# Two hybrid attention layers, then a conformer-style attention, convolution and feed-forward block

A Trainium2 kernel in Tile, and a series of changes to it. Each change is traced through the code, then its result is given.

The kernel keeps the activations `x` for 256 tokens in SBUF and streams weights by `SY.dma_start` into `raw` tiles. `split` cuts each tile into an F32R high part and a remainder, and `products` adds three matmuls per `k` into an `mm` bank, sixteen `k` steps per projection. `proj_last` holds a whole weight chunk in `xs`, `kb`, `whi` and `wlo` tiles so that the first token half can be normalised while the second is still multiplied. `proj_first` runs all high-part matmuls while the pieces of an `Rms` arrive, and defers the `lo` subtractions of `s` 2 to 7 behind `pre.last[1]`. Tile orders reads and writes and hands out slots at the first write, and `pin` holds chosen TensorE instructions in program order.

## The inputs

The reference program's inputs, by name, type and shape:

~~~text
x: float32 [1, 256, 2048]
mem: float32 [1, 256, 2048]
w_in: float32 [2, 2048, 8278]
b_forget: float32 [2, 6]
w_mem_kv: float32 [2, 2048, 1024]
w_out: float32 [2, 2048, 2048]
ln_gain: float32 [2, 2048]
ln_bias: float32 [2, 2048]
g_mix_pre_2: float32 [1, 2048]
w_in_2: float32 [1, 2048, 5120]
b_glu_2: float32 [1, 2048]
w_dw_2: float32 [1, 31, 1024]
b_dw_2: float32 [1, 1024]
ln_conv_g_2: float32 [1, 1024]
ln_conv_b_2: float32 [1, 1024]
w_out_2: float32 [1, 2048, 2048]
g_mix_post_2: float32 [1, 2048]
g_ffn_pre_2: float32 [1, 2048]
w_ff1_2: float32 [1, 2048, 8192]
w_ff2_2: float32 [1, 8192, 2048]
g_ffn_post_2: float32 [1, 2048]
~~~

## The kernel

This version passes the check below.

~~~python
import math
from contextlib import ExitStack, nullcontext
import numpy as np
import concourse.bass as bass
import concourse.tile as tile
from concourse import mybir
from concourse._compat import with_exitstack
F32 = mybir.dt.float32
F32R = mybir.dt.float32r
AF = mybir.ActivationFunctionType
ALU = mybir.AluOpType
AX = mybir.AxisListType
P = 128
S = 256
D = 2048
KT = 16
HD = 128
ALPHA = 4.0 ** 0.25
NEG = -1e30
KS = 2
NSUB = KT // KS
HP = 300
NW = 3
NKB = 10
TAPS = 31
CN = 1536
@with_exitstack
def hybrid_then_conformer(
    ctx, tc, x_tok, x_t, mem_t, w_small, w_in, w_kv, w_out, b_fg, ln_g, ln_b,
    w_in2, w_out2, w_ff1, w_ff2, b_glu, g_post, g_fpost,
    gvec, cvec, consts, out,
):
    nc = tc.nc
    V, A, T, SY = nc.vector, nc.scalar, nc.tensor, nc.sync
    one = ctx.enter_context(tc.tile_pool(name="one", bufs=1))
    pool = ctx.enter_context(tc.tile_pool(name="work", bufs=2))
    psum = ctx.enter_context(tc.tile_pool(name="psum", bufs=2, space=bass.MemoryType.PSUM))
    def sb(tag, shape, bufs, dt=F32):
        return pool.tile(shape, dt, name=tag, tag=tag, bufs=bufs)
    def ps(tag, bufs):
        return psum.tile([P, 512], F32, name=tag, tag=tag, bufs=bufs)
    def mm_ps():
        return ps("mm", 4)
    def sc_ps():
        return ps("sc", 2)
    def tp_ps():
        return ps("tp", 2)
    cst = one.tile([P, CN], F32, name="cst")
    mask = cst[:, 0:384]
    dist = cst[:, 384:768]
    ident = cst[:, 768:896]
    tri = cst[:, 896:1024]
    cos128 = cst[:, 1024:1152].rearrange("p (t d) -> p t d", t=2)
    sin128 = cst[:, 1152:1280].rearrange("p (t d) -> p t d", t=2)
    cos64 = cst[:, 1280:1344].rearrange("p (t d) -> p t d", t=2)
    sin64 = cst[:, 1344:1408].rearrange("p (t d) -> p t d", t=2)
    ones = cst[:, 1408:1536]
    RNG = ((0, 128), (128, 384))
    background = []
    def run_background(n):
        for _ in range(n):
            if background:
                background.pop(0)()
    eps = one.tile([P, 2], F32, name="eps")
    V.memset(eps[:, 0:1], 1e-5)
    V.memset(eps[:, 1:2], 1e-6)
    def split(src, hi, lo, ahead=(0, 0)):
        with tc.high_priority(ahead[0]):
            A.copy(hi, src)
        with tc.high_priority(ahead[1]):
            V.tensor_tensor(lo, src, hi.bitcast(F32), op=ALU.subtract)
    def load(dst, src):
        tc.keep_in_program_order(SY.dma_start(dst, src))
    def load_group(src, g, tag, bufs):
        raw = sb("raw", [P, 4, S], 4)
        SY.dma_start(raw, src[:, g * 4:(g + 1) * 4, :])
        grp = new_group(tag, bufs)
        split(raw, *grp, (HP, HP))
        return grp
    def load_t(src, tag, bufs):
        return [load_group(src, g, tag, bufs) for g in range(4)]
    floor = []
    def load_w(w, s, tags, ahead=(HP, HP)):
        raw = sb("raw", [P, KS, 512], 4)
        SY.dma_start(raw, w[:, s * KS:(s + 1) * KS, :])
        (ht, hn), (lt, ln) = tags
        hi = sb(ht, [P, KS, 512], hn, F32R)
        lo = sb(lt, [P, KS, 512], ln, F32R)
        with tc.issue_after(floor[-1]) if floor else nullcontext():
            split(raw, hi, lo, ahead)
        return hi, lo
    W_TAGS = (("whi", NW), ("wlo", NW))
    X_TAGS = (("xs", 8), ("xs", 8))
    K_TAGS = (("kb", NKB), ("kb", NKB))
    LAST = [X_TAGS] * 4 + [K_TAGS] + [W_TAGS] * 3
    V_TAGS = (("v", 4), ("v", 4))
    FIRST = [V_TAGS] * 2 + [K_TAGS] * 3 + [W_TAGS] * 3
    def pin(ins):
        tc.keep_in_program_order(ins)
    def products(o, xs, t, k, hi, lo, pinned=False):
        xh, xl = xs
        ts = slice(t * P, (t + 1) * P)
        a = T.matmul(o, xh[:, k % 4, ts], hi, start=(k == 0), stop=False)
        if pinned:
            pin(a)
        T.matmul(o, xh[:, k % 4, ts], lo, start=False, stop=False)
        T.matmul(o, xl[:, k % 4, ts], hi, start=False, stop=(k == KT - 1))
    def proj(xg, w, done, per_sub=0, fetch=None, subs=range(NSUB), pss=None):
        if pss is None:
            pss = [mm_ps(), mm_ps()]
        for s in subs:
            if fetch is not None and s % 2 == 0:
                xg.append(fetch(s // 2))
            hi, lo = load_w(w, s, W_TAGS)
            for kk in range(KS):
                k = s * KS + kk
                for t in range(2):
                    products(pss[t], xg[k // 4], t, k, hi[:, kk, :], lo[:, kk, :])
            run_background(per_sub)
        if s == NSUB - 1:
            for t in range(2):
                done(t, pss[t])
        return pss
    def preload_sqrt():
        r = sb("sm", [P, 1], 8)
        tc.keep_in_program_order(A.activation(r, eps[:, 0:1], AF.Sqrt))
    def proj_last(xg, w, done, mid=None):
        ws = [load_w(w, s, LAST[s]) for s in range(NSUB)]
        preload_sqrt()
        at = {7: 0, 9: 1, 12: 2, 14: 3} if mid else {}
        for t in range(2):
            o = mm_ps()
            for k in range(KT):
                hi, lo = ws[k // KS]
                products(o, xg[k // 4], t, k, hi[:, k % KS, :], lo[:, k % KS, :], mid and t == 1)
                if t == 1 and k in at:
                    mid(0, at[k])
            done(t, o)
    def proj_first(pre, w, done):
        xg = pre.groups
        ws = []
        for s in range(NSUB):
            if s < 2:
                ws.append(load_w(w, s, FIRST[s]))
            else:
                raw = sb("raw", [P, KS, 512], 4) if s < 6 else sb("kb", [P, KS, 512], NKB)
                SY.dma_start(raw, w[:, s * KS:(s + 1) * KS, :])
                (ht, hn), (lt, ln) = FIRST[s]
                hi = sb(ht, [P, KS, 512], hn, F32R)
                lo = sb(lt, [P, KS, 512], ln, F32R)
                with tc.high_priority(HP):
                    A.copy(hi, raw)
                ws.append((hi, lo, raw))
        pss = [mm_ps(), mm_ps()]
        def hi_part(t, ks):
            ts = slice(t * P, (t + 1) * P)
            for k in ks:
                xh, xl = xg[k // 4]
                hi = ws[k // KS][0][:, k % KS, :]
                pin(T.matmul(pss[t], xh[:, k % 4, ts], hi, start=(k == 0), stop=False))
                T.matmul(pss[t], xl[:, k % 4, ts], hi, start=False, stop=False)
        hi_part(0, range(14))
        pre.piece(1, 0)
        hi_part(0, range(14, 16))
        pre.piece(1, 1)
        hi_part(1, range(4))
        pre.piece(1, 2)
        hi_part(1, range(4, 8))
        pre.piece(1, 3)
        hi_part(1, range(8, 16))
        with tc.issue_after(pre.last[1]):
            for hi, lo, raw in ws[2:]:
                floor.append(V.tensor_tensor(lo, raw, hi.bitcast(F32), op=ALU.subtract).ins)
        for t in range(2):
            ts = slice(t * P, (t + 1) * P)
            for k in range(KT):
                a = T.matmul(pss[t], xg[k // 4][0][:, k % 4, ts], ws[k // KS][1][:, k % KS, :],
                             start=False, stop=(k == KT - 1))
                pin(a)
            done(t, pss[t])
    def proj_small(xg, w, n, done):
        ws = []
        for s in range(2):
            raw = sb("raw", [P, 8, 128], 4)
            SY.dma_start(raw[:, :, :n], w[:, s * 8:(s + 1) * 8, :])
            hi = sb("whi", [P, 8, 128], NW, F32R)
            lo = sb("wlo", [P, 8, 128], NW, F32R)
            split(raw[:, :, :n], hi[:, :, :n], lo[:, :, :n], (HP, HP))
            ws.append((hi, lo))
        o = mm_ps()[:n, 0:S]
        for k in range(KT):
            hi, lo = ws[k // 8]
            xh, xl = xg[k // 4]
            wh, wl = hi[:, k % 8, :n], lo[:, k % 8, :n]
            T.matmul(o, wh, xh[:, k % 4, :], start=(k == 0), stop=False)
            T.matmul(o, wh, xl[:, k % 4, :], start=False, stop=False)
            T.matmul(o, wl, xh[:, k % 4, :], start=False, stop=(k == KT - 1))
        done(o)
    def transpose4(src, n=4, pinned=False):
        pt = tp_ps()
        for j in range(n):
            a = T.transpose(pt[:, j * P:(j + 1) * P], src[:, j * P:(j + 1) * P], ident)
            if pinned:
                pin(a)
        return pt
    def to_split(src, grp, t):
        pt = transpose4(src)
        hi, lo = grp
        ts = slice(t * P, (t + 1) * P)
        v = pt.rearrange("p (k c) -> p k c", k=4)
        A.copy(hi[:, :, ts], v)
        V.tensor_tensor(lo[:, :, ts], v, hi[:, :, ts].bitcast(F32), op=ALU.subtract)
    def to_split_scaled(src, grp, t, g):
        pt = transpose4(src, pinned=True)
        hi, lo = grp
        ts = slice(t * P, (t + 1) * P)
        for c in range(4):
            v = pt[:, c * P:(c + 1) * P]
            gc = g[:, c:c + 1]
            a = A.mul(hi[:, c, ts], v, gc)
            b = V.scalar_tensor_tensor(lo[:, c, ts], v, gc, hi[:, c, ts].bitcast(F32),
                                       op0=ALU.mult, op1=ALU.subtract)
        return a.ins, b.ins
    def new_group(tag, bufs):
        return (sb(tag, [P, 4, S], bufs, F32R), sb(tag, [P, 4, S], bufs, F32R))
    def head_tiles(src_tok, dst, t, scales):
        pt = transpose4(src_tok)
        v = pt.rearrange("p (k c) -> p k c", k=4)
        ts = slice(t * P, (t + 1) * P)
        for a, b, sc in scales:
            if sc is None:
                A.copy(dst[:, a:b, ts], v[:, a:b, :])
            else:
                A.mul(dst[:, a:b, ts], v[:, a:b, :], sc)
    def kb_tile():
        return sb("kb", [P, 4, S], NKB)
    SCALE = HD ** -0.5
    def rope(src, dst, cos, sin, t, nh, half):
        sv = src.rearrange("p (h two d) -> p h two d", h=nh, two=2)
        dv = dst.rearrange("p (h two d) -> p h two d", h=nh, two=2)
        x1, x2 = sv[:, :, 0, :], sv[:, :, 1, :]
        shp = [P, nh, half]
        cb = cos[:, t:t + 1, :].to_broadcast(shp)
        sbc = sin[:, t:t + 1, :].to_broadcast(shp)
        a = sb("rt", [P, 256], 4)
        b = sb("rt", [P, 256], 4)
        av = a[:, :nh * half].rearrange("p (h d) -> p h d", h=nh)
        bv = b[:, :nh * half].rearrange("p (h d) -> p h d", h=nh)
        V.tensor_tensor(av, x1, cb, op=ALU.mult)
        V.tensor_tensor(bv, x2, sbc, op=ALU.mult)
        V.tensor_tensor(dv[:, :, 0, :], av, bv, op=ALU.subtract)
        c = sb("rt", [P, 256], 4)
        d = sb("rt", [P, 256], 4)
        cv = c[:, :nh * half].rearrange("p (h d) -> p h d", h=nh)
        dv2 = d[:, :nh * half].rearrange("p (h d) -> p h d", h=nh)
        V.tensor_tensor(cv, x2, cb, op=ALU.mult)
        V.tensor_tensor(dv2, x1, sbc, op=ALU.mult)
        V.tensor_tensor(dv[:, :, 1, :], cv, dv2, op=ALU.add)
    def attention(qT, kT, v, bias, causal, emit):
        sp = sc_ps()
        if causal:
            rng = RNG
            T.matmul(sp[:, 0:128], qT[:, 0:128], kT[:, 0:128], start=True, stop=True)
            T.matmul(sp[:, 128:384], qT[:, 128:256], kT, start=True, stop=True)
        else:
            rng = ((0, 256), (256, 512))
            for t in range(2):
                T.matmul(sp[:, t * 256:(t + 1) * 256], qT[:, t * P:(t + 1) * P], kT, start=True, stop=True)
        if bias is None:
            s = sp
        else:
            s = sb("s", [P, 384], 3)
            bias(s, sp)
        nmx = sb("nmx", [P, 2], 3)
        p = sb("p", [P, 512], 2)
        for t in range(2):
            a, b = rng[t]
            V.tensor_reduce(nmx[:, t:t + 1], s[:, a:b], AX.X, ALU.max, negate=True)
            A.activation(p[:, a:b], s[:, a:b], AF.Exp, bias=nmx[:, t:t + 1])
        nb = 3 if causal else 4
        pt = transpose4(p, nb)
        pT = sb("pT", [P, 512], 2)
        A.copy(pT[:, :nb * P], pt[:, :nb * P])
        po = tp_ps()
        blocks = ((0,), (1, 2)) if causal else ((0, 1), (2, 3))
        for t in range(2):
            bl = blocks[t]
            for i, j in enumerate(bl):
                T.matmul(po[:, t * 256:t * 256 + 129], pT[:, j * P:(j + 1) * P], v[:, i, :],
                         start=(i == 0), stop=(i == len(bl) - 1))
        pv = po.rearrange("p (t c) -> p t c", t=2)
        rec = sb("rec", [P, 2], 3)
        V.reciprocal(rec, pv[:, :, 128])
        for t in range(2):
            emit(t, pv[:, t, 0:128], rec[:, t:t + 1])
    def v_tile(row_scale=None):
        vt = sb("v", [P, 2, 4, 129], 4)
        V.memset(vt[:, :, :, 128:129], 1.0)
        def fill(t, ps_):
            src = ps_.rearrange("p (h d) -> p h d", h=4)
            if row_scale is None:
                A.copy(vt[:, t, :, 0:128], src)
            else:
                A.mul(vt[:, t, :, 0:128], src, row_scale[t])
        return vt, fill
    def row512(src):
        g = sb("gb", [P, 512], 2)
        load(g, src.to_broadcast([P, 512]))
        return g
    def rstd_of(v, e, scale, tag="sm", bufs=8):
        r = sb(tag, [P, 1], bufs)
        A.activation(r, v, AF.Sqrt, bias=eps[:, e:e + 1], scale=scale)
        V.reciprocal(r, r)
        return r
    x = one.tile([P, 2, D], F32, name="x")
    cv = one.tile([P, 8, TAPS + 3], F32, name="cv")
    bfg = one.tile([P, 2, 6], F32, name="bfg")
    gv = one.tile([P, 2, KT], F32, name="gv")
    def qk_done(grp, scales, roped=False, row_scale=None):
        def f(t, pss):
            tok = sb("tok", [P, 512], 4)
            if row_scale is not None:
                A.mul(tok, pss, row_scale[t])
            elif roped:
                rope(pss, tok, cos128, sin128, t, 4, 64)
            else:
                A.copy(tok, pss)
            head_tiles(tok, grp, t, scales)
        return f
    def mem_proj(l, first):
        mk = kb_tile()
        mv, fill = v_tile()
        mg = []
        def fetch(g):
            if first and g == 2:
                load(cst, consts)
            return load_group(mem_t, g, *(("xs", 8) if first else ("kb", NKB)))
        proj(mg, w_kv[l, 0], qk_done(mk, ((0, 4, None),)), fetch=fetch)
        proj(mg, w_kv[l, 1], fill)
        return mk, mv
    def hybrid(l, xg, mem):
        score = sb("score", [P, 384], 1)
        biasd = sb("biasd", [P, 384], 1)
        c = sb("c", [P, 2, 6], 1)
        iw = sb("iw", [P, 2, 16], 1)
        ikT = sb("ikT", [P, S], 1)
        def small_done(pss):
            z = sb("fl", [P, 2, 6], 8)
            raw = sb("tok", [P, 512], 4)
            A.copy(raw[0:86, 0:S], pss[0:86, 0:S])
            for t in range(2):
                ts = slice(t * P, (t + 1) * P)
                pt = tp_ps()
                T.transpose(pt[:, 0:86], raw[0:86, ts], ident[0:86, 0:86])
                ik = sb("tok", [P, 512], 4)
                rope(pt[:, 0:64], ik[:, 0:64], cos64, sin64, t, 1, 32)
                V.tensor_copy(ik[:, 64:128], ik[:, 0:64])
                V.tensor_scalar(iw[:, t, :], pt[:, 64:80], 0.03125, None, op0=ALU.mult)
                V.tensor_tensor(z[:, t, :], pt[:, 80:86], bfg[:, l, :], op=ALU.add)
                pt2 = transpose4(ik, 1)
                A.copy(ikT[:, ts], pt2[:, 0:P])
            na = sb("fl", [P, 2, 6], 8)
            V.tensor_scalar(na, z, -1.0, None, op0=ALU.mult)
            V.tensor_tensor(na, na, z, op=ALU.min)
            e = sb("fl", [P, 2, 6], 8)
            A.activation(e, na, AF.Exp)
            u = sb("fl", [P, 2, 6], 8)
            V.tensor_scalar(u, e, 1.0, None, op0=ALU.add)
            ln = sb("fl", [P, 2, 6], 8)
            A.activation(ln, u, AF.Ln)
            r = sb("fl", [P, 2, 6], 8)
            V.reciprocal(r, u)
            V.tensor_scalar(u, u, 1.0, None, op0=ALU.subtract)
            V.tensor_tensor(e, e, u, op=ALU.subtract)
            V.tensor_tensor(e, e, r, op=ALU.mult)
            V.tensor_tensor(ln, ln, e, op=ALU.add)
            V.tensor_scalar(z, z, 0.0, None, op0=ALU.min)
            V.tensor_tensor(z, z, ln, op=ALU.subtract)
            cp = tp_ps()
            T.matmul(cp[:, 0:6], tri, z[:, 0, :], start=True, stop=True)
            T.matmul(cp[:, 8:14], ones, z[:, 0, :], start=True, stop=False)
            T.matmul(cp[:, 8:14], tri, z[:, 1, :], start=False, stop=True)
            for t in range(2):
                V.tensor_copy(c[:, t, :], cp[:, t * 8:t * 8 + 6])
        proj_small(xg, w_small[l], 86, small_done)
        V.tensor_copy(score, mask)
        def index_scores(j, qt):
            for h in range(8):
                hh = j * 8 + h
                rows = slice((h % 2) * 64, (h % 2) * 64 + 64)
                sp = sc_ps()
                q = qt[rows, h // 2, :]
                T.matmul(sp[:, 0:128], q[:, 0:128], ikT[rows, 0:128], start=True, stop=True)
                T.matmul(sp[:, 128:384], q[:, 128:256], ikT[rows, :], start=True, stop=True)
                rl = sb("s", [P, 384], 3)
                A.activation(rl, sp[:, 0:384], AF.Relu)
                for t in range(2):
                    a, b = RNG[t]
                    V.scalar_tensor_tensor(score[:, a:b], rl[:, a:b], iw[:, t, hh:hh + 1],
                                           score[:, a:b], op0=ALU.mult, op1=ALU.add)
        def select():
            for t in range(2):
                a, b = RNG[t]
                for _ in range(8):
                    m8 = sb("m8", [P, 8], 2)
                    V.max(m8, score[:, a:b])
                    V.match_replace(score[:, a:b], m8, score[:, a:b], -3e38)
            V.tensor_scalar(biasd, score, -2e38, NEG, op0=ALU.is_gt, op1=ALU.mult)
            V.tensor_tensor(biasd, biasd, mask, op=ALU.add)
        for j in range(2):
            qt = kb_tile()
            def iq_done(t, pss, qt=qt):
                tok = sb("tok", [P, 512], 4)
                rope(pss, tok, cos64, sin64, t, 8, 32)
                head_tiles(tok, qt, t, ((0, 4, None),))
            proj(xg, w_in[l, j], iq_done)
            index_scores(j, qt)
        select()
        o = sb("big", [P, 2, D], 1)
        def store_o(col):
            def emit(t, pv, rec):
                V.tensor_scalar(o[:, t, col:col + 128], pv, rec, None, op0=ALU.mult)
            return emit
        mq = kb_tile()
        proj(xg, w_in[l, 2], qk_done(mq, ((0, 4, SCALE),)))
        for h in range(4):
            attention(mq[:, h, :], mem[0][:, h, :], mem[1][:, :, h, :], None, False, store_o(1536 + h * 128))
        if l == 0:
            load(x, x_tok)
            load(cv, cvec)
            load(gv, gvec)
        QK = (((0, 4, SCALE),), ((0, 4, None),), ((0, 2, SCALE), (2, 4, None)))
        def q_of(st, h):
            return st[0][:, h, :] if h < 4 else st[2][:, h - 4, :]
        def k_of(st, h):
            return st[1][:, h, :] if h < 4 else st[2][:, h - 2, :]
        dqk = [kb_tile() for _ in range(3)]
        for j in range(3):
            proj(xg, w_in[l, 3 + j], qk_done(dqk[j], QK[j], True))
        def dsa_head(h, v):
            def bias(s, sp):
                V.tensor_tensor(s, sp[:, 0:384], biasd, op=ALU.add)
            attention(q_of(dqk, h), k_of(dqk, h), v, bias, True, store_o(768 + h * 128))
        vt = [None] * 3
        for j in range(3):
            vt[j], fill = v_tile()
            proj(xg, w_in[l, 6 + j], fill)
            if j < 2:
                for h in range(4 * j, min(4 * j + 4, 6)):
                    dsa_head(h, vt[j][:, :, h % 4, :])
        def fox_head(h):
            v = vt[1][:, :, 2 + h, :] if h < 2 else vt[2][:, :, h - 2, :]
            cp = tp_ps()
            for t in range(2):
                T.matmul(cp[:, t * P:(t + 1) * P], c[:, t, h:h + 1].to_broadcast([P, P]), ident,
                         start=True, stop=True)
            nck = sb("nck", [P, 384], 2)
            V.tensor_tensor(nck[:, 0:128], mask[:, 0:128], cp[:, 0:128], op=ALU.subtract)
            V.tensor_tensor(nck[:, 128:384], mask[:, 128:384], cp[:, 0:256], op=ALU.subtract)
            def bias(s, sp):
                for t in range(2):
                    a, b = RNG[t]
                    V.scalar_tensor_tensor(s[:, a:b], nck[:, a:b], c[:, t, h:h + 1], sp[:, a:b],
                                           op0=ALU.add, op1=ALU.add)
            attention(q_of(fqk, h), k_of(fqk, h), v, bias, True, store_o(h * 128))
        fqk = [kb_tile() for _ in range(3)]
        for j in range(3):
            proj(xg, w_in[l, 9 + j], qk_done(fqk[j], QK[j]))
            for h in ((), range(4), range(4, 6))[j]:
                fox_head(h)
        yg = []
        for j in range(4):
            grp = new_group("kb", NKB)
            def gate_done(t, pss, j=j, grp=grp):
                tok = sb("tok", [P, 512], 4)
                A.activation(tok, pss, AF.Silu)
                V.tensor_tensor(tok, tok, o[:, t, j * 512:(j + 1) * 512], op=ALU.mult)
                to_split(tok, grp, t)
            proj(xg, w_in[l, 12 + j], gate_done)
            yg.append(grp)
        gain = sb("big", [P, 2, D], 1)
        load(gain[:, 0, :], ln_g[l:l + 1, :].to_broadcast([P, D]))
        load(gain[:, 1, :], ln_b[l:l + 1, :].to_broadcast([P, D]))
        st = sb("st", [P, 2, 4, 6], 1)
        def out_done(n):
            def f(t, pss):
                z = x[:, t, n * 512:(n + 1) * 512]
                V.scalar_tensor_tensor(z, z, ALPHA, pss, op0=ALU.mult, op1=ALU.add)
                V.bn_stats(st[:, t, n, :], z)
                if n == 3:
                    norm(t)
            return f
        def norm(t):
            mv = sb("mv", [P, 2], 2)
            V.bn_aggr(mv, st[:, t, :, :])
            rs = rstd_of(mv[:, 1:2], 0, 1.0)
            for n in range(4):
                sl = slice(n * 512, (n + 1) * 512)
                z = x[:, t, sl]
                V.scalar_tensor_tensor(z, z, mv[:, 0:1], gain[:, 0, sl], op0=ALU.subtract, op1=ALU.mult)
                V.scalar_tensor_tensor(z, z, rs, gain[:, 1, sl], op0=ALU.mult, op1=ALU.add)
                after(t, n)
        for n in range(3):
            proj(yg, w_out[l, n], out_done(n))
        if l == 0:
            groups = [new_group("xs", 8) for _ in range(4)]
            def after(t, n):
                to_split(x[:, t, n * 512:(n + 1) * 512], groups[n], t)
            preload_sqrt()
            proj(yg, w_out[l, 3], out_done(3))
            return groups
        pre = Rms(0)
        def after(t, n):
            pass
        proj_last(yg, w_out[l, 3], out_done(3), pre.piece)
        return pre
    class Rms:
        def __init__(self, i):
            self.gain = gv[:, i, :]
            self.groups = []
            self.ss = sb("ss", [P, 2, 4], 2)
            self.rs = [None] * 2
        def piece(self, t, n):
            if t == 0:
                self.groups.append(new_group("xs", 8))
            src = x[:, t, n * 512:(n + 1) * 512]
            last = to_split_scaled(src, self.groups[n], t, self.gain[:, n * 4:(n + 1) * 4])
            if n == 3:
                self.last = last
                with tc.issue_after(last[0]):
                    for m in range(4):
                        sq_piece(self.ss, x[:, t, m * 512:(m + 1) * 512], t, m)
                self.rs[t] = rms_scale(self.ss, t, "rs", 4)
    def rms_scale(ss, t, tag="sm", bufs=8):
        v = sb("sm", [P, 1], 8)
        V.tensor_reduce(v, ss[:, t, :], AX.X, ALU.add)
        return rstd_of(v, 1, 1.0 / D, tag, bufs)
    def sq_piece(ss, src, t, n):
        j = sb("tok", [P, 512], 4)
        A.activation(j, src, AF.Square, accum_out=ss[:, t, n:n + 1])
    m0 = mem_proj(0, True)
    load(bfg, b_fg)
    xg = load_t(x_t, "xs", 8)
    xg = hybrid(0, xg, m0)
    m1 = mem_proj(1, False)
    pre = hybrid(1, xg, m1)
    ag, rs_in = pre.groups, pre.rs
    NP = 30
    QK2 = (((0, 4, SCALE),), ((0, 4, None),))
    hT = sb("big", [P, 8, NP + S], 1)
    V.memset(hT[:, :, 0:NP], 0.0)
    ct = [sb("v", [P, 1024], 4) for _ in range(2)]
    def conv_group(g):
        acc = sb("rt", [P, S], 4)
        def tap(i):
            def f():
                src = hT[:, g, i:i + S]
                if i == 0:
                    V.tensor_scalar(acc, src, cv[:, g, 0:1], cv[:, g, TAPS:TAPS + 1],
                                    op0=ALU.mult, op1=ALU.add)
                else:
                    V.scalar_tensor_tensor(acc, src, cv[:, g, i:i + 1], acc, op0=ALU.mult, op1=ALU.add)
            return f
        for i in range(TAPS):
            background.append(tap(i))
        def back():
            pt = tp_ps()
            for t in range(2):
                T.transpose(pt[:, t * P:(t + 1) * P], acc[:, t * P:(t + 1) * P], ident)
            for t in range(2):
                A.copy(ct[t][:, g * P:(g + 1) * P], pt[:, t * P:(t + 1) * P])
        background.append(back)
    def u_done(j):
        gb = row512(b_glu[:, j * 512:(j + 1) * 512])
        def f(t, pss):
            u = sb("tok", [P, 512], 4)
            V.scalar_tensor_tensor(u, pss, rs_in[t], gb, op0=ALU.mult, op1=ALU.add)
            A.activation(u[:, 256:512], u[:, 256:512], AF.Sigmoid)
            V.tensor_tensor(u[:, 0:256], u[:, 0:256], u[:, 256:512], op=ALU.mult)
            pt = transpose4(u, 2)
            A.copy(hT[:, 2 * j:2 * j + 2, NP + t * P:NP + (t + 1) * P],
                   pt[:, 0:256].rearrange("p (c t) -> p c t", c=2))
            if t == 1:
                conv_group(2 * j)
                conv_group(2 * j + 1)
        return f
    proj_first(pre, w_in2[0], u_done(0))
    for j in range(1, 4):
        proj(ag, w_in2[j], u_done(j), per_sub=4)
    yg = []
    for j in range(2):
        qs, ks = kb_tile(), kb_tile()
        proj(ag, w_in2[4 + 3 * j], qk_done(qs, QK2[0], row_scale=rs_in), per_sub=4)
        proj(ag, w_in2[5 + 3 * j], qk_done(ks, QK2[1], row_scale=rs_in), per_sub=4)
        vt, fill = v_tile(rs_in)
        proj(ag, w_in2[6 + 3 * j], fill, per_sub=4)
        grp = new_group("kb", NKB)
        y = [sb("tok", [P, 512], 4) for _ in range(2)]
        for h in range(4):
            slope = 2.0 ** (-8.0 * (j * 4 + h + 1) / 8)
            def bias(s, sp):
                V.scalar_tensor_tensor(s, dist, slope, sp[:, 0:384], op0=ALU.mult, op1=ALU.add)
            def emit(t, pv, rec):
                A.mul(y[t][:, h * P:(h + 1) * P], pv, rec)
            attention(qs[:, h, :], ks[:, h, :], vt[:, :, h, :], bias, True, emit)
        for t in range(2):
            to_split(y[t], grp, t)
        yg.append(grp)
    half = [proj(yg, w_out2[n], None, per_sub=4, subs=range(2)) for n in range(2)]
    for n in range(2):
        proj(yg, w_out2[n], None, per_sub=4, subs=range(2, 4), pss=half[n])
    run_background(len(background))
    st = sb("st", [P, 2, 4, 6], 1)
    cg = [new_group("kb", NKB) for _ in range(2)]
    for t in range(2):
        for i in range(2):
            V.bn_stats(st[:, t, i, :], ct[t][:, i * 512:(i + 1) * 512])
        mv = sb("mv", [P, 2], 2)
        V.bn_aggr(mv, st[:, t, 0:2, :])
        rs = rstd_of(mv[:, 1:2], 0, 1.0)
        for i in range(2):
            z = sb("tok", [P, 512], 4)
            V.tensor_scalar(z, ct[t][:, i * 512:(i + 1) * 512], mv[:, 0:1], rs, op0=ALU.subtract, op1=ALU.mult)
            pt = transpose4(z)
            y = sb("tok", [P, 512], 4)
            for c in range(4):
                g = i * 4 + c
                A.activation(y[:, c * P:(c + 1) * P], pt[:, c * P:(c + 1) * P], AF.Silu,
                             scale=cv[:, g, TAPS + 1:TAPS + 2], bias=cv[:, g, TAPS + 2:TAPS + 3])
            ts = slice(t * P, (t + 1) * P)
            split(y.rearrange("p (k c) -> p k c", k=4), cg[i][0][:, :, ts], cg[i][1][:, :, ts])
    yg += cg
    mg = sb("big", [P, 2, D], 1)
    ss = sb("ss", [P, 2, 4], 2)
    def out2_done(n):
        g = row512(g_post[:, n * 512:(n + 1) * 512])
        def f(t, pss):
            sq_piece(ss, pss, t, n)
            V.tensor_tensor(mg[:, t, n * 512:(n + 1) * 512], pss, g, op=ALU.mult)
            if n == 3:
                rs = rms_scale(ss, t)
                for m in range(4):
                    z = x[:, t, m * 512:(m + 1) * 512]
                    V.scalar_tensor_tensor(z, mg[:, t, m * 512:(m + 1) * 512], rs, z,
                                           op0=ALU.mult, op1=ALU.add)
        return f
    for n in range(2):
        proj(yg, w_out2[n], out2_done(n), subs=range(4, NSUB), pss=half[n])
    proj(yg, w_out2[2], out2_done(2))
    ffn = Rms(1)
    proj_last(yg, w_out2[3], out2_done(3), ffn.piece)
    fg = ffn.groups
    acc = sb("big", [P, 2, D], 1)
    fss = sb("ss", [P, 2, 4], 2)
    for r in range(4):
        hg = []
        for j in range(4):
            grp = new_group("kb", NKB)
            def ff1_done(t, pss):
                tok = sb("tok", [P, 512], 4)
                A.activation(tok, pss, AF.Relu, scale=ffn.rs[t])
                V.tensor_tensor(tok, tok, tok, op=ALU.mult)
                to_split(tok, grp, t)
            if r == 0 and j == 0:
                proj_first(ffn, w_ff1[0], ff1_done)
            else:
                proj(fg, w_ff1[r * 4 + j], ff1_done)
            hg.append(grp)
        def ff2_done(n):
            if r == 3:
                g = row512(g_fpost[:, n * 512:(n + 1) * 512])
            def f(t, pss):
                a = acc[:, t, n * 512:(n + 1) * 512]
                if r == 0:
                    A.copy(a, pss)
                else:
                    V.tensor_tensor(a, a, pss, op=ALU.add)
                if r == 3:
                    sq_piece(fss, a, t, n)
                    V.tensor_tensor(a, a, g, op=ALU.mult)
                    if n == 3:
                        finish(t)
            return f
        def finish(t):
            rs = rms_scale(fss, t)
            for m in range(4):
                z = x[:, t, m * 512:(m + 1) * 512]
                V.scalar_tensor_tensor(z, acc[:, t, m * 512:(m + 1) * 512], rs, z,
                                       op0=ALU.mult, op1=ALU.add)
                SY.dma_start(out[:, t, m * 512:(m + 1) * 512], z)
        for n in range(4):
            if r == 3 and n == 3:
                proj_last(hg, w_ff2[r, n], ff2_done(n))
            else:
                proj(hg, w_ff2[r, n], ff2_done(n))
def _chunks(w, cols=None):
    w = np.asarray(w)
    if cols is not None:
        w = w[:, cols]
    k, n = w.shape
    return np.ascontiguousarray(w.reshape(k // P, P, n // 512, 512).transpose(2, 1, 0, 3))
def _constants():
    q = np.arange(P)[:, None]
    m0 = np.arange(128)[None, :] <= q
    m1 = np.arange(256)[None, :] <= q + 128
    causal = np.concatenate([m0, m1], 1)
    mask = np.where(causal, 0.0, NEG)
    d = np.concatenate([np.arange(128)[None, :] - q, np.arange(256)[None, :] - (q + 128)], 1)
    dist = np.where(causal, d, -1e33)
    ident = np.eye(P)
    tri = (np.arange(P)[:, None] <= np.arange(P)[None, :]).astype(np.float32)
    def rope(half):
        inv = np.float32(10000.0) ** (-np.arange(half, dtype=np.float32) / np.float32(half))
        ang = np.arange(S, dtype=np.float32)[:, None] * inv.astype(np.float32)[None, :]
        lay = lambda a: a.reshape(2, P, half).transpose(1, 0, 2).reshape(P, 2 * half)
        return lay(np.cos(ang)), lay(np.sin(ang))
    c128, s128 = rope(64)
    c64, s64 = rope(32)
    return np.concatenate(
        [mask, dist, ident, tri, c128, s128, c64, s64, np.ones((P, P))], 1).astype(np.float32)
def _layout(inp):
    f = {k: np.asarray(v) for k, v in inp.items()}
    off = np.cumsum([0, 768, 768, 768, 768, 6, 768, 768, 768, 768, 1024, 64, 16, 512, 512])
    fq, fk, fv, fgt, fl, dq, dk, dv, dg, iq, ik, iw, mq, mg = [
        np.arange(off[i], off[i + 1]) for i in range(14)]
    cat = np.concatenate
    cols = cat([iq, mq, dq[:512], dk[:512], dq[512:], dk[512:], dv, fv,
                fq[:512], fk[:512], fq[512:], fk[512:], fgt, dg, mg])
    small = cat([ik, iw, fl])
    tok = lambda a: np.ascontiguousarray(a[0].reshape(2, P, D).transpose(1, 0, 2))
    tr = lambda a: np.ascontiguousarray(a[0].T.reshape(KT, P, S).transpose(1, 0, 2))
    w_in = f["w_in"]
    a = np.arange
    uc = cat([cat([3072 + 256 * j + a(256), 4096 + 256 * j + a(256)]) for j in range(4)])
    qkv = cat([cat([b * 1024 + 512 * j + a(512) for b in range(3)]) for j in range(2)])
    gcol = uc - 3072
    per = lambda v: np.ascontiguousarray(v.reshape(-1, 8, P).transpose(2, 1, 0))
    cvec = cat([per(f["w_dw_2"][0]), per(f["b_dw_2"]), per(f["ln_conv_g_2"]), per(f["ln_conv_b_2"])], 2)
    gvec = np.stack([f[n][0].reshape(KT, P).T for n in ("g_mix_pre_2", "g_ffn_pre_2")], 1)
    ff2 = f["w_ff2_2"][0].reshape(4, D, D)
    return [
        tok(f["x"]), tr(f["x"]), tr(f["mem"]),
        np.stack([w_in[l][:, small].reshape(KT, P, 86).transpose(1, 0, 2) for l in range(2)]),
        np.stack([_chunks(w_in[l], cols) for l in range(2)]),
        np.stack([_chunks(f["w_mem_kv"][l]) for l in range(2)]),
        np.stack([_chunks(f["w_out"][l]) for l in range(2)]),
        np.ascontiguousarray(np.broadcast_to(f["b_forget"][None], (P, 2, 6))),
        f["ln_gain"], f["ln_bias"],
        _chunks(f["w_in_2"][0], cat([uc, qkv])),
        _chunks(f["w_out_2"][0]),
        _chunks(f["w_ff1_2"][0]),
        np.stack([_chunks(ff2[r]) for r in range(4)]),
        f["b_glu_2"][:, gcol],
        f["g_mix_post_2"], f["g_ffn_post_2"], gvec,
        cvec, _constants(),
    ]
def kernel(**inputs):
    import concourse.bacc as _bacc
    from concourse.bass_utils import run_bass_kernel_spmd as _run
    nc = _bacc.Bacc("TRN2", target_bir_lowering=False, num_devices=1)
    arrays, args = {}, []
    for i, a in enumerate(_layout(inputs)):
        a = np.ascontiguousarray(a)
        name = f"in_{i}_dram"
        arrays[name] = a
        args.append(nc.dram_tensor(name, a.shape, mybir.dt.from_np(a.dtype), kind="ExternalInput").ap())
    args.append(nc.dram_tensor("out_0_dram", (P, 2, D), F32, kind="ExternalOutput").ap())
    with tile.TileContext(nc, schedule_with_timeline_sim=True) as tc:
        hybrid_then_conformer(tc, *args)
    r = _run(nc, [arrays], core_ids=[0])
    got = np.asarray(r.results[0]["out_0_dram"])
    return np.ascontiguousarray(got.transpose(1, 0, 2)).reshape(1, S, D)
~~~

## The check

Each version is built for the chip and then run in the instruction-level simulator with its race detector on. The run must end, and the outputs must be finite and agree with the reference within bounds. A version can fail by a data race (a PSUM bank conflict among them), a semaphore race, a deadlock, NaN or inf, wrong values, a read of memory that it has not written, or a refusal by the build. The simulator fills memory that was never written with NaN and refuses most reads of bytes that still belong to an earlier tile. Tile gives a tile its slot at its first write; tiles of one tag take their slots in the order in which the code first writes them, while other ready work may be reordered; a deadlock over slots is found when the kernel is built.

## Change 1, to the kernel above

~~~diff
--- before.py
+++ after.py
@@ -196,12 +196,10 @@
             T.matmul(o, wh, xl[:, k % 4, :], start=False, stop=False)
             T.matmul(o, wl, xh[:, k % 4, :], start=False, stop=(k == KT - 1))
         done(o)
-    def transpose4(src, n=4, pinned=False):
+    def transpose4(src, n=4):
         pt = tp_ps()
         for j in range(n):
-            a = T.transpose(pt[:, j * P:(j + 1) * P], src[:, j * P:(j + 1) * P], ident)
-            if pinned:
-                pin(a)
+            T.transpose(pt[:, j * P:(j + 1) * P], src[:, j * P:(j + 1) * P], ident)
         return pt
     def to_split(src, grp, t):
         pt = transpose4(src)
@@ -211,7 +209,7 @@
         A.copy(hi[:, :, ts], v)
         V.tensor_tensor(lo[:, :, ts], v, hi[:, :, ts].bitcast(F32), op=ALU.subtract)
     def to_split_scaled(src, grp, t, g):
-        pt = transpose4(src, pinned=True)
+        pt = transpose4(src)
         hi, lo = grp
         ts = slice(t * P, (t + 1) * P)
         for c in range(4):
~~~

The change drops the `pinned` parameter of `transpose4`, so the transposes that `to_split_scaled` issues are no longer passed to `pin`. Two things are to be checked: whether the unpinned transposes in `piece` and the pinned matmuls of `proj_last` and `hi_part` can always be ordered so that every `tp` and `xs` slot is released, and whether each transpose still reads `x` only after `norm` or `out2_done` has written it.

In `proj_last`, `ws[0]` to `ws[3]` fill all eight `xs` slots and serve `k` 0 to 7. `mid(0, 0)` stands after `k` 7 of `t == 1`, and the pieces of `t == 0` ask for eight `xs` tiles. A transpose needs `x`, `ident` and one of two `tp` slots. When pieces 0 and 1 hold both `tp` slots, their `A.mul` and `V.scalar_tensor_tensor` wait for `xs`. Those slots come free by the `t == 1` products of `k` 0 to 7, which need `yg`, weights and an `mm` bank, but no `tp` tile. The matmuls of `hi_part` follow these products in pinned order and wait for the groups as data. Every wait points back to earlier code, so each slot returns.

Half 0 of `x` is written inside `done(0, o)`, by `norm(0)` or `out2_done(3)`, before the `t == 1` loop. Half 1 is written in `done(1, o)`, before `proj_first` calls `piece(1, n)`. Tile records this read after write, and the edge holds each transpose, pinned or not.

Verdict: it passes the check.

Result: the version passed the check.

## Change 2, to the kernel above

~~~diff
--- before.py
+++ after.py
@@ -143,7 +143,7 @@
             if s < 2:
                 ws.append(load_w(w, s, FIRST[s]))
             else:
-                raw = sb("raw", [P, KS, 512], 4) if s < 6 else sb("kb", [P, KS, 512], NKB)
+                raw = sb("raw", [P, KS, 512], 4) if s < 4 else sb("kb", [P, KS, 512], NKB)
                 SY.dma_start(raw, w[:, s * KS:(s + 1) * KS, :])
                 (ht, hn), (lt, ln) = FIRST[s]
                 hi = sb(ht, [P, KS, 512], hn, F32R)
@@ -168,6 +168,7 @@
         hi_part(1, range(4, 8))
         pre.piece(1, 3)
         hi_part(1, range(8, 16))
+        pre.sums()
         with tc.issue_after(pre.last[1]):
             for hi, lo, raw in ws[2:]:
                 floor.append(V.tensor_tensor(lo, raw, hi.bitcast(F32), op=ALU.subtract).ins)
@@ -506,13 +507,11 @@
             groups = [new_group("xs", 8) for _ in range(4)]
             def after(t, n):
                 to_split(x[:, t, n * 512:(n + 1) * 512], groups[n], t)
-            preload_sqrt()
             proj(yg, w_out[l, 3], out_done(3))
             return groups
         pre = Rms(0)
-        def after(t, n):
-            pass
-        proj_last(yg, w_out[l, 3], out_done(3), pre.piece)
+        after = pre.piece
+        proj_last(yg, w_out[l, 3], out_done(3))
         return pre
     class Rms:
         def __init__(self, i):
@@ -527,7 +526,9 @@
             last = to_split_scaled(src, self.groups[n], t, self.gain[:, n * 4:(n + 1) * 4])
             if n == 3:
                 self.last = last
-                with tc.issue_after(last[0]):
+        def sums(self):
+            for t in range(2):
+                with tc.issue_after(self.last[0]):
                     for m in range(4):
                         sq_piece(self.ss, x[:, t, m * 512:(m + 1) * 512], t, m)
                 self.rs[t] = rms_scale(self.ss, t, "rs", 4)
~~~

The change moves two more raw weight tiles of `proj_first` to `kb`, gathers the square sums in a new `sums`, runs the first `Rms` pieces from `norm`, and drops a `preload_sqrt`. Two things are to be checked: whether pieces issued from `norm(0)` get `xs` slots although `proj_last`'s second half still reads its `X_TAGS` weights, and whether ten `kb` slots cover all `kb` tiles live in `proj_first`.

`LAST` puts `s` 0 to 3 of `proj_last` under `xs`: eight tiles, eight slots, read for `k` 0 to 7 at both values of `t`. `norm(0)` now issues `piece(0, n)` before the `t == 1` products are traced, and its pinned transposes can fill both `tp` slots while `A.mul` waits for `xs`. With `mid` at `None`, those products are unpinned. They need `yg`, weights and one of four `mm` banks, so they are ready work that may pass the waiting pieces. After `k` 7 all eight `xs` slots are back. `piece(1, n)` runs twice, but `groups` grows only for `t == 0`, and the second run writes equal values.

In `proj_first`, `K_TAGS` give `s` 2 to 4 three `hi` and three `lo` tiles; the raws of `s` 4 to 7 make ten, which is `NKB`. The ten tiles before them, `yg` and the `K_TAGS` pair of `proj_last`, end with its matmuls. The two that `to_split` writes in `ff1_done` come after the subtractions, which end the raws.

`sums` sets both `rs` entries before `done` reads them. The dropped `preload_sqrt` wrote nothing but a scratch `sm` tile that no line reads.

Verdict: it passes the check.

Result: the version passed the check.

## Change 3, to the kernel above

~~~diff
--- before.py
+++ after.py
@@ -168,6 +168,7 @@
         hi_part(1, range(4, 8))
         pre.piece(1, 3)
         hi_part(1, range(8, 16))
+        pre.sums()
         with tc.issue_after(pre.last[1]):
             for hi, lo, raw in ws[2:]:
                 floor.append(V.tensor_tensor(lo, raw, hi.bitcast(F32), op=ALU.subtract).ins)
@@ -527,7 +528,9 @@
             last = to_split_scaled(src, self.groups[n], t, self.gain[:, n * 4:(n + 1) * 4])
             if n == 3:
                 self.last = last
-                with tc.issue_after(last[0]):
+        def sums(self):
+            for t in range(2):
+                with tc.issue_after(self.last[0]):
                     for m in range(4):
                         sq_piece(self.ss, x[:, t, m * 512:(m + 1) * 512], t, m)
                 self.rs[t] = rms_scale(self.ss, t, "rs", 4)
~~~

The change takes the square sums and `rms_scale` calls out of `piece` into a method `sums`, which `proj_first` calls once for both halves after the last `hi_part`. Two things are to be checked: whether `x` still holds the values that `piece` transposed when `sums` reads it, and whether both entries of `rs` are set before any `done` callback reads them.

`piece` transposes `x[:, t, n * 512:(n + 1) * 512]`, and `sums` squares the same eight slices. It is called after the last `hi_part`. The later writers of `x` are the `z` updates, in `out2_done` for `pre` and in `finish` for `ffn`. Tile orders a write behind earlier reads of the same bytes, so the squares see what the transposes saw. `self.last` then belongs to `piece(1, 3)`, so the eight `A.activation` calls follow that piece's last `A.mul`, whose inputs do not come from them. Their `j` outputs are eight `tok` tiles for four slots, and each slot returns when its own activation ends.

`sums` loops `t` over 0 and 1 and assigns `self.rs[t]` while the code is traced; `done(t, pss[t])` stands below it in `proj_first`. `rs_in` is the list object `pre.rs`, which the `f` that `u_done` returns indexes only when `f` is called, and `ff1_done` reads `ffn.rs[t]` in the same way. Both entries hold tiles by then, and the read after write makes each `done` wait for `V.reciprocal`.

Verdict: it passes the check.

Result: the version passed the check.

## Change 4, on top of change 3

~~~diff
--- before.py
+++ after.py
@@ -143,7 +143,7 @@
             if s < 2:
                 ws.append(load_w(w, s, FIRST[s]))
             else:
-                raw = sb("raw", [P, KS, 512], 4) if s < 6 else sb("kb", [P, KS, 512], NKB)
+                raw = sb("raw", [P, KS, 512], 4) if s < 4 else sb("kb", [P, KS, 512], NKB)
                 SY.dma_start(raw, w[:, s * KS:(s + 1) * KS, :])
                 (ht, hn), (lt, ln) = FIRST[s]
                 hi = sb(ht, [P, KS, 512], hn, F32R)
~~~

The change leaves the raw tiles of `s` 2 and 3 in `proj_first` under `raw`, and puts those of `s` 4 to 7 under `kb`. Two things are to be checked: whether the `kb` tiles that must be live together before the deferred subtractions fit in `NKB` slots, and whether earlier `kb` tiles, such as `yg`, are released without waiting on anything in `proj_first`.

`FIRST` gives `s` 2, 3 and 4 the `K_TAGS`: three `hi` and three `lo` tiles. The raws of `s` 4 to 7 add four, which makes ten, and `NKB` is 10. The loop first writes seven of them, and the three `lo` come with the deferred subtractions. Every `hi` thus exists without a subtraction, `hi_part` can run on to `piece(1, 3)`, and the subtractions find three slots. They end the raws, so `to_split` in `ff1_done`, which writes the next two `kb` tiles, gets slots that wait for no `done`. Under `raw` remain `s` 0 to 3, four tiles for four slots.

Before them `kb` holds `yg`, four groups of two, and the pair of `s` 4 in `proj_last`: ten. Their last readers are the `t == 1` matmuls of `proj_last`. The pieces pinned between these need `xs` slots, released by `k` 0 to 7 ahead of `mid(0, 0)`, and `tp` slots, returned by each piece's own `A.mul` and `V.scalar_tensor_tensor`. All ten come free without work of `proj_first`.

Verdict: it passes the check.

Result: the version passed the check.

## Change 5, on top of change 1

~~~diff
--- before.py
+++ after.py
@@ -143,7 +143,7 @@
             if s < 2:
                 ws.append(load_w(w, s, FIRST[s]))
             else:
-                raw = sb("raw", [P, KS, 512], 4) if s < 6 else sb("kb", [P, KS, 512], NKB)
+                raw = sb("raw", [P, KS, 512], 4) if s < 4 else sb("kb", [P, KS, 512], NKB)
                 SY.dma_start(raw, w[:, s * KS:(s + 1) * KS, :])
                 (ht, hn), (lt, ln) = FIRST[s]
                 hi = sb(ht, [P, KS, 512], hn, F32R)
@@ -168,6 +168,7 @@
         hi_part(1, range(4, 8))
         pre.piece(1, 3)
         hi_part(1, range(8, 16))
+        pre.sums()
         with tc.issue_after(pre.last[1]):
             for hi, lo, raw in ws[2:]:
                 floor.append(V.tensor_tensor(lo, raw, hi.bitcast(F32), op=ALU.subtract).ins)
@@ -525,7 +526,9 @@
             last = to_split_scaled(src, self.groups[n], t, self.gain[:, n * 4:(n + 1) * 4])
             if n == 3:
                 self.last = last
-                with tc.issue_after(last[0]):
+        def sums(self):
+            for t in range(2):
+                with tc.issue_after(self.last[0]):
                     for m in range(4):
                         sq_piece(self.ss, x[:, t, m * 512:(m + 1) * 512], t, m)
                 self.rs[t] = rms_scale(self.ss, t, "rs", 4)
~~~

The change moves the raw tiles of `s` 4 and 5 in `proj_first` to `kb`, and moves the square sums from `piece` into `sums`, called after the last `hi_part`. Two things are to be checked: whether all `kb` tiles live until the deferred subtractions fit in `NKB` slots, and whether both `rs` entries are computed from unchanged `x` before a `done` callback reads them.

`K_TAGS` serve `s` 2, 3 and 4, so three `hi` and three `lo` tiles are `kb`. With the raws of `s` 4, 5, 6 and 7 that is ten, and `NKB` is 10; `raw` keeps `s` 0 to 3 in four slots. The ten `kb` tiles before them, eight of `yg` and the pair of `s` 4 in `proj_last`, are last read by the matmuls of `proj_last`. The subtractions follow `pre.last[1]` of `piece(1, 3)`. Its transposes need half 1 of `x` and a `tp` slot, neither of which needs a `kb` tile of `proj_first`. The subtractions therefore run, write the last three `kb` tiles and end the raws, which leaves slots for the two `kb` tiles that `to_split` writes in `ff1_done`.

`sums` stands between the last `hi_part` and `done(t, pss[t])`. It squares four slices per half and assigns `self.rs[0]` and `self.rs[1]`. The later writers of `x`, in `out2_done` and `finish`, are ordered behind these reads. `rs_in` is the list `pre.rs` itself, and the `f` of `u_done` and `ff1_done` index their list when called, so both tiles are there and `V.reciprocal` precedes each use.

Verdict: it passes the check.

Result: the version passed the check.

## Change 6, to the kernel above

~~~diff
--- before.py
+++ after.py
@@ -143,13 +143,12 @@
             if s < 2:
                 ws.append(load_w(w, s, FIRST[s]))
             else:
-                raw = sb("raw", [P, KS, 512], 4) if s < 6 else sb("kb", [P, KS, 512], NKB)
+                raw = sb("raw", [P, KS, 512], 4)
                 SY.dma_start(raw, w[:, s * KS:(s + 1) * KS, :])
                 (ht, hn), (lt, ln) = FIRST[s]
                 hi = sb(ht, [P, KS, 512], hn, F32R)
                 lo = sb(lt, [P, KS, 512], ln, F32R)
-                with tc.high_priority(HP):
-                    A.copy(hi, raw)
+                A.copy(hi, raw)
                 ws.append((hi, lo, raw))
         pss = [mm_ps(), mm_ps()]
         def hi_part(t, ks):
~~~

The change allocates all raw weight tiles of `proj_first` under `raw` with four slots, and issues the `A.copy` into `hi` of `s` 2 to 7 without raised priority. Two things are to be checked: whether every `raw` tile can get its slot without waiting on a subtraction that itself waits for `pre.last[1]`, and whether each `hi` copy can be scheduled before the pinned `hi_part` matmul that reads it.

`load_w` passes the raw tiles of `s` 0 and 1 straight to `split`, so their slots return. The raws of `s` 2 to 5 then hold all four `raw` slots. Each has two readers: `A.copy(hi, raw)` and the subtraction into `lo`, which stands under `tc.issue_after(pre.last[1])`. The raw of `s` 6 is a fifth tile, and its `SY.dma_start` waits until one of those subtractions has run.

The copies of `s` 2 to 5 need their loaded raws and `kb` or `whi` slots, which the matmuls of `proj_last` give back, and with or without raised priority the read after write puts each before its matmul. The copy of `s` 6 reads the raw that has no slot. `hi_part(0, range(14))` reads that `hi` at `k` 12, since 12 // `KS` is 6.

`pre.last[1]` is the last `V.scalar_tensor_tensor` of `piece(1, 3)`, whose transposes are pinned behind the matmul of `k` 12. So the fifth raw waits for a subtraction, the subtraction for `piece(1, 3)`, the piece for `k` 12, and `k` 12 for the fifth raw. The circle is closed with four slots against five tiles, and the build deadlocks.

Verdict: it deadlocks.

Result: the version deadlocked.

~~~text
DeadlockException: Deadlock detected!
Tile raw_9053 (needed by I-9054, InstDMACopy from kernel.py::147) is waiting for a slot of tag 'raw' (without tag= or offset=, a tile's tag is its name) of pool 'work' (bufs=4); all of that tag's slots are held by raw_9033, raw_9038, raw_9043, raw_9048.
If the tiles on a line above must be live at the same time, raise bufs= for their tag or give some of them another tag.
  line 767, in kernel: with tile.TileContext(nc, schedule_with_timeline_sim=True) as tc:
~~~

## Change 7, to the kernel above

~~~diff
--- before.py
+++ after.py
@@ -506,13 +506,11 @@
             groups = [new_group("xs", 8) for _ in range(4)]
             def after(t, n):
                 to_split(x[:, t, n * 512:(n + 1) * 512], groups[n], t)
-            preload_sqrt()
             proj(yg, w_out[l, 3], out_done(3))
             return groups
         pre = Rms(0)
-        def after(t, n):
-            pass
-        proj_last(yg, w_out[l, 3], out_done(3), pre.piece)
+        after = pre.piece
+        proj_last(yg, w_out[l, 3], out_done(3))
         return pre
     class Rms:
         def __init__(self, i):
~~~

The change removes `preload_sqrt` from layer 0, and in layer 1 sets `after` to `pre.piece` and calls `proj_last` without `mid`. Two things are to be checked: whether pieces issued from `norm(0)` can get `xs` slots although `proj_last`'s second half still reads its `X_TAGS` weights, and whether issuing the `t == 1` pieces from both `norm` and `proj_first` leaves `groups`, `ss` and `rs` right.

The pairs of `s` 0 to 3 in `proj_last` hold all eight `xs` slots, the last pair until the `t == 1` products of `k` 7. `norm(0)` now issues `piece(0, n)` ahead of those products, and its pinned transposes can take both `tp` slots while `A.mul` waits for `xs`. `mid` is `None`, so the products are unpinned. Ready with `yg`, weights and an `mm` bank, they may pass the waiting pieces, and they free the slots.

`groups` grows only under `if t == 0`, once per `n` from `norm(0)`: four groups. `norm(1)` and `proj_first` both run `piece(1, n)` on the same `x`; the second run rewrites equal values before `hi_part(1, ...)` reads them. `accum_out` makes the first write of each `ss` column in the passing kernel, so it stores its own sum, here the same sum twice. `self.rs[1]` then names the newer tile. Five `rs` tiles pass through four slots, as the replaced one ends with its `V.reciprocal`.

The removed `preload_sqrt` wrote nothing but a scratch `sm` tile that no line reads.

Verdict: it passes the check.

Result: the version passed the check.
